# A change to a kernel

A Trainium2 kernel in raw Bass. Each change is traced through the code before it is run; then its result is given, and at the end why.

## The inputs

From the reference program:

~~~python
D_MODEL = 1024
BATCH = 1
SEQ = 1024
DEPTH = 2
RET_HEADS = 4
RET_QK_DIM = 256
RET_V_DIM = 512
RET_CHUNK = 128
RET_IN = 2 * RET_HEADS * RET_QK_DIM + 2 * RET_HEADS * RET_V_DIM
ATT_Q_HEADS = 16
ATT_KV_HEADS = 4
ATT_GROUP = ATT_Q_HEADS // ATT_KV_HEADS
ATT_HEAD_DIM = 64
WINDOW = 128
ATT_IN = (ATT_Q_HEADS + 2 * ATT_KV_HEADS) * ATT_HEAD_DIM
D_FF = 4 * D_MODEL
N_MIXERS = 2
N_RET_LAYERS = (DEPTH + 1) // 2
N_ATT_LAYERS = DEPTH // 2
EPS = 1e-6
NEG_INF = -1e30
kernel_name = "hybrid_retention_swa_sink_alibi_encoder"
_drawn_inputs = setup_inputs
def setup_inputs(seed: int = 0) -> dict:
    key = jax.random.key(seed)
    ks = jax.random.split(key, 16)
    f32 = jnp.float32
    def w(k, shape, fan_in):
        return jax.random.normal(k, shape, f32) * (fan_in ** -0.5)
    def gain(k):
        return 1.0 + 0.05 * jax.random.normal(k, (DEPTH, D_MODEL), f32)
    base = jnp.log1p(-jnp.exp2(-5.0 - jnp.arange(RET_HEADS, dtype=f32)))
    return {
        "x": jax.random.normal(ks[0], (BATCH, SEQ, D_MODEL), f32),
        "w_in_ret": w(ks[1], (N_RET_LAYERS, D_MODEL, RET_IN), D_MODEL),
        "w_out_ret": w(ks[2], (N_RET_LAYERS, RET_HEADS * RET_V_DIM, D_MODEL), RET_HEADS * RET_V_DIM),
        "log_decay_fwd": base[None] * (1.0 + 0.05 * jax.random.normal(ks[3], (N_RET_LAYERS, RET_HEADS), f32)),
        "log_decay_bwd": base[None] * (1.0 + 0.05 * jax.random.normal(ks[4], (N_RET_LAYERS, RET_HEADS), f32)),
        "w_in_attn": w(ks[5], (N_ATT_LAYERS, D_MODEL, ATT_IN), D_MODEL),
        "w_out_attn": w(ks[6], (N_ATT_LAYERS, ATT_Q_HEADS * ATT_HEAD_DIM, D_MODEL), ATT_Q_HEADS * ATT_HEAD_DIM),
        "sink_logits": 0.5 * jax.random.normal(ks[7], (N_ATT_LAYERS, ATT_Q_HEADS), f32),
        "g_pre_mix": gain(ks[8]),
        "g_post_mix": gain(ks[9]),
        "g_pre_mlp": gain(ks[10]),
        "g_post_mlp": gain(ks[11]),
        "w_up": w(ks[12], (DEPTH, D_MODEL, D_FF), D_MODEL),
        "w_down": w(ks[13], (DEPTH, D_FF, D_MODEL), D_FF),
    }
def setup_inputs(seed=0):
    import zlib
    import numpy as np
    out = dict(_drawn_inputs(seed))
    spreads = {}
    factors = {'sink_logits': 7.537}
    for name, (base, spread) in spreads.items():
        noise = np.random.default_rng([zlib.crc32(name.encode()), seed]).standard_normal(out[name].shape)
        drawn = base * np.exp(spread * noise) if base else spread * noise
        out[name] = __import__('jax').numpy.asarray(drawn.astype(out[name].dtype))
    for name, factor in factors.items():
        out[name] = (out[name] * factor).astype(out[name].dtype)
    return out
~~~

## The kernel

This version passes the check below. Parts that the changes do not touch are left out, as marked.

~~~python
import concourse.bass as bass
from concourse import mybir
P = 128
D = 1024
T = 1024
KT = D // P
TB = T // P
HALF = 512
RH, DK, DV = 4, 256, 512
NQ, NV = RH * DK, RH * DV
AH, AG, HD = 16, 4, 64
FF = 4 * D
EPS = 1e-6
BIG = 1e30
RAW = 2
WS = 4
UNIT = 1024
CR = 4
R_UNITS, R_PROJ, R_SCORE, R_OUT = 16, 24, 18, 8
G_UNITS, G_OUT = 4, 16
TAIL = 24
M_PROJ = 4
A_UNITS, A_CORE, A_SCORE = 6, 16, 64
# ... lines 24 to 29 stand in the diff
    b = {}
    def at(name):
        b[name] = (unit, proj, score, out, ff)
# ... lines 33 to 39 left out
    at("O1"); unit += N_O1 * G_UNITS; out += (N_O1 - 2) * G_OUT + TAIL
    at("E3"); score += 16
    at("M1"); unit += N_M * G_UNITS; proj += N_M * M_PROJ; out += (N_M - 2) * G_OUT + TAIL; ff += N_M * M_PROJ
# ... lines 43 to 48 stand in the diff
    def __call__(self, ins):
        ins.then_inc(self.sem, 1)
        self.n += 1
        self.eng.wait_ge(self.sem, self.base + self.n)
    def enter(self, i, stride):
        self.start, self.stride, self.base = self.n, stride, i * stride
# ... lines 55 to 57 left out
def build(nc, x, w_in_ret, w_out_ret, log_decay_fwd, log_decay_bwd, w_in_attn, w_out_attn, sink_logits,
          g_pre_mix, g_post_mix, g_pre_mlp, g_post_mlp, w_up, w_down, out):
    f32, f32r, f16, i32 = mybir.dt.float32, mybir.dt.float32r, mybir.dt.float16, mybir.dt.int32
    ACT, ALU, AX = mybir.ActivationFunctionType, mybir.AluOpType, mybir.AxisListType
    at = [(nc.sbuf_base + 63) // 64 * 64]
    def sb(name, shape, dt, offset=None):
        size = 4
        for s in shape[1:]:
            size *= s
        size = (size // 2 if dt == f16 else size) + 31 & -32
        if offset is None:
            offset, at[0] = at[0], at[0] + size
        assert offset + size <= nc.sbuf_usable_end, (name, offset + size, nc.sbuf_usable_end)
        return nc.alloc_sbuf_tensor_at(name, shape, dt, offset=offset)
    hT = [sb("hT_hi", [P, KT, T], f32r), sb("hT_lo", [P, KT, T], f32r)]
    w_raw = sb("w_raw", [P, RAW, UNIT], f32)
    w_split = [sb("w_hi", [P, WS, UNIT], f32r), sb("w_lo", [P, WS, UNIT], f32r)]
    ident = sb("ident", [P, P], f32)
# ... lines 76 to 79 left out
    decay = sb("decay", [P, 2, RH], f32)
    decay_now = sb("decay_now", [P, 2], f32)
    slope = sb("slope", [P, AH], f32)
# ... lines 83 to 92 stand in the diff
    arena = (at[0] + 63) // 64 * 64
    at[0] = arena
    r_qT = [sb("r_qT_hi", [P, 2, T], f32r), sb("r_qT_lo", [P, 2, T], f32r)]
    r_kT = [sb("r_kT_hi", [P, 2, T], f32r), sb("r_kT_lo", [P, 2, T], f32r)]
    r_v = [sb("r_v_hi", [P, TB, DV], f32r), sb("r_v_lo", [P, TB, DV], f32r)]
    MASK = 2 * T - P
    dist16 = sb("dist16", [P, MASK], f16)
    r_aT = [sb("r_aT_hi", [P, 2, HALF], f32r), sb("r_aT_lo", [P, 2, HALF], f32r)]
    mask = sb("mask", [P, MASK], f32)
    r_am = sb("r_am", [P, 2, HALF], f32)
    r_os = sb("r_os", [P, 4, HALF], f32)
    r_e = sb("r_e", [P, HALF], f32)
    r_sd = sb("r_sd", [P, HALF], f32)
    dist_i = sb("dist_i", [P, MASK], i32, offset=arena)
    at[0] = arena
    aT = [sb("aT_hi", [P, 2, 2, T], f32r), sb("aT_lo", [P, 2, 2, T], f32r)]
    y = sb("y", [P, TB, D], f32)
    relu = sb("relu", [P, 2, HALF], f32)
    relu_sq = sb("relu_sq", [P, 2, HALF], f32)
    squares = relu_sq[:, :, :].rearrange("p a t -> p (a t)")
    xt = sb("xt", [P, 3, D], f32)
    xn = sb("xn", [P, 2, D], f32)
    gain_post = sb("gain_post", [P, D], f32)
    gain_pre = sb("gain_pre", [P, D], f32)
    at[0] = arena
# ... lines 118 to 130 stand in the diff
    x_out = [None, x_mid[0], x_mid[1], x_mid[2], out[0]]
    post = [None, g_post_mix[0], g_post_mlp[0], g_post_mix[1], g_post_mlp[1]]
    pre = [g_pre_mix[0], g_pre_mlp[0], g_pre_mix[1], g_pre_mlp[1], None]
    sem = nc.alloc_semaphore
    raw_loaded = [sem(f"raw_loaded{i}") for i in range(RAW)]
    unit_hi = sem("unit_hi")
    unit_split = sem("unit_split")
    proj_done, proj_free = sem("proj_done"), sem("proj_free")
    score_done, score_free = sem("score_done"), sem("score_free")
    out_done, out_free = sem("out_done"), sem("out_free")
    proj_hi = sem("proj_hi")
    consts = sem("consts")
    params = sem("params")
# ... lines 144 to 165 left out
    max_ready = sem("max_ready")
    exp_ready = sem("exp_ready")
    inv_ready = sem("inv_ready")
    p_ready = sem("p_ready")
    attn_done, attn_free = sem("attn_done"), sem("attn_free")
    attn_out = [sem(f"attn_out{i}") for i in range(2)]
    credited = [unit_split, proj_done, proj_free, score_done, score_free, out_done, out_free,
                aT_hi_ready, aT_ready, pv_done, attn_done, attn_free, p_ready, sq_ready]
    def part(k, n=P):
        return slice(k * n, (k + 1) * n)
    def cut(pair, *idx):
# ... lines 177 to 182 stand in the diff
        @block.sync
        def _(sp):
            for s in credited:
# ... lines 186 to 188 left out
            def load(n, slot, dst, src):
                sp.wait_ge(unit_split, CR + n - RAW + 1)
                sp.dma_start(dst, src).then_inc(raw_loaded[slot], 16)
# ... lines 192 to 210 left out
            def load_outputs(phase, groups, w, stored, each):
                n0 = BASE[phase][0]
                with sp.Fori(0, groups // 2) as i:
                    stores = sp.snap(i * each + (16 + each))
                    slot_free = sp.snap(i * (2 * G_UNITS) + (n0 + CR - RAW + 1))
                    for st in stored:
                        sp.wait_ge(st, stores)
# ... lines 218 to 227 stand in the diff
                down = w_down[layer]
                for u in range(2):
                    load(n0 + u, u, by_column(u), up[:, :, part(u)])
# ... lines 231 to 255 left out
        def _(pool):
            pool.memset(ident[:, :], 0.0).then_inc(consts, 1)
            pool.wait_ge(consts, 1)
            pool.affine_select(out=ident[:, :], in_=ident[:, :], compare_op=ALU.not_equal, fill=1.0, base=0,
                               pattern=[[-1, P]], channel_multiplier=1).then_inc(consts, 1)
            pool.memset(ones[:, :], 1.0).then_inc(consts, 1)
            pool.memset(eps_t[:, :], EPS).then_inc(consts, 1)
            for i in range(AH):
                pool.memset(slope[:, i:i + 1], -2.0 ** (-8.0 * (i + 1) / AH)).then_inc(consts, 1)
            pool.iota(dist_i[:, :], pattern=[[1, MASK]], base=-(T - P), channel_multiplier=-1).then_inc(consts, 1)
            pool.iota(a_iota[:, :], pattern=[[1, 3 * P]], base=-P, channel_multiplier=-1).then_inc(consts, 1)
            pool.wait_ge(consts, 6 + AH)
            def cut_unit(slot, loaded, dst, n):
                pool.wait_ge(raw_loaded[slot], loaded)
                raw = w_raw[:, slot, :]
                pool.tensor_tensor(dst[0], raw, one.broadcast_to([P, UNIT]), ALU.mult).then_inc(unit_hi, 1)
                pool.wait_ge(unit_hi, n + 1)
                pool.tensor_tensor(dst[1], raw, dst[0].bitcast(f32), ALU.subtract).then_inc(unit_split, 1)
            with pool.Fori(0, RH) as h:
                for i in range(R_UNITS):
                    free_at = {0: -3, 1: -2, 2: -1, 3: 0, 4: 2, 5: 4, 6: 6, 7: 8}.get(i, 16 if i < 12 else 17 + i - 12)
# ... lines 277 to 299 stand in the diff
                    pool.wait_ge(x_loaded[s], 16 * (e * (3, 3, 2)[s] + tb // 3 + 1))
                    pool.wait_ge(z_ready, (e - 1) * TB + tb + 1)
# ... lines 302 to 309 stand in the diff
                add_residual(e, {3: lambda: first(0), 5: lambda: first(1)})
                pool.wait_ge(out_done, CR + o0)
                for u in range(2):
                    cut_unit(u, loaded0 + 32, wslot(2 + u, slice(None)), n0 + 2 + u)
                pool.wait_ge(proj_done, CR + p0 + M_PROJ)
                for u in range(2):
                    cut_unit(u, loaded0 + 48, wslot(u, slice(None)), n0 + 4 + u)
                with pool.Fori(1, N_M - 1) as g:
                    for u in range(2):
                        pool.wait_ge(proj_done, g * M_PROJ + (CR + p0 + 3 + u))
                        cut_unit(u, g * 32 + (loaded0 + 32), wslot(2 + u, slice(None)), g * G_UNITS + (n0 + 2 + u))
                    for u in range(2):
                        pool.wait_ge(out_done, g * G_OUT + (CR + o0))
                        cut_unit(u, g * 32 + (loaded0 + 48), wslot(u, slice(None)), g * G_UNITS + (n0 + 4 + u))
                g = N_M - 1
# ... lines 325 to 338 stand in the diff
                else:
                    pool.wait_ge(out_done, CR + o0 - 8 * (j < 2))
                cut_unit(j % RAW, loaded0 + 80 * gp + 32 * (j // RAW + 1), wslot(j, slice(None)), n0 + gp * A_UNITS + j)
            add_residual(2, {3: lambda: cut_q(0, 0), 5: lambda: cut_q(0, 1)})
            for gp in range(2):
# ... lines 344 to 346 left out
                for u in range(2):
                    pool.wait_ge(proj_done, CR + p0 + gp * A_PROJ + 2 * (u + 1))
                    cut_unit(u, loaded0 + 80 * gp + 80, wslot(u, slice(None)), n0 + gp * A_UNITS + 4 + u)
# ... lines 350 to 366 stand in the diff
            def mm3(dst, stat, mov, first, last):
                pe.matmul(dst, stat[0], mov[0], start=first, stop=False)
                pe.matmul(dst, stat[0], mov[1], start=False, stop=False)
                return pe.matmul(dst, stat[1], mov[0], start=False, stop=last)
            def unit_ready(n):
                pe.wait_ge(unit_split, n + (CR + 1))
            def transpose_norm(phase, tb):
                s0 = BASE[phase][2]
                pe.wait_ge(xn_ready, int(phase[1]) * TB + tb + 1)
                for j in range(2):
                    pe.wait_ge(score_free, CR + s0 + 2 * tb + j - 1)
                    for k in range(4):
                        mm = pe.transpose(score_bank[j][:, part(k)], xn[:, tb % 2, part(4 * j + k)], ident[:, :])
                    mm.then_inc(score_done, 1)
            def hT_ready(phase, halves):
                pe.wait_ge(score_free, CR + BASE[phase][2] + 8 * halves)
            def project(slot, th, bank, free):
                pe.wait_ge(proj_free, free)
# ... lines 385 to 391 stand in the diff
            _, p0, s0, o0, _ = BASE["R"]
            with pe.Fori(0, RH) as h:
                n, pj, sj = h * R_UNITS, h * R_PROJ + (CR + p0), h * R_SCORE + (CR + s0)
# ... lines 395 to 398 left out
                for b in range(TB):
                    pe.wait_ge(proj_free, pj + (8 + b - 1))
                    for k in range(KT):
                        if b == 0 and k % 2 == 0:
                            unit_ready(n + (4 + k // 2))
                        mm = mm3(proj_bank[b % 2][:, :], cut(hT, k, part(b)), wslot(k // 2, part(k % 2, HALF)),
# ... lines 405 to 407 left out
                    def scores(b):
                        j = 9 * th + b
                        if th == 0 and b == 0:
                            pe.wait_ge(proj_free, pj + 8)
                        pe.wait_ge(score_free, sj + (j - 1))
                        for k in range(2):
                            mm = mm3(score_bank[j % 2][:, :], cut(r_kT, k, part(b)), cut(r_qT, k, part(th, HALF)),
                                     k == 0, k == 1)
                        mm.then_inc(score_done, 1)
                    def values(b):
                        if th == 0 and b == 0:
                            pe.wait_ge(proj_free, pj + 16)
                        pe.wait_ge(aT_ready, h * 16 + (CR + 8 * th + b + 1))
                        for dt in range(4):
                            if b == 0:
                                pe.wait_ge(out_free, h * 8 + (CR + o0 + 4 * th + dt - 3))
                            mm = mm3(out_bank[dt][:, :], cut(r_v, b, part(dt)), cut(r_aT, b % 2), b == 0, b == TB - 1)
                            if b == TB - 1:
                                mm.then_inc(out_done, 1)
                        if b < TB - 1:
                            mm.then_inc(pv_done, 1)
# ... lines 429 to 514 left out
            n0, p0, s0, _, _ = BASE["A"]
            with pe.Fori(0, 2) as gp:
                n, pj, sj = gp * A_UNITS + n0, gp * A_PROJ + (CR + p0), gp * A_SCORE + (CR + s0)
# ... lines 518 to 522 left out
                for b in range(TB):
                    pe.wait_ge(proj_free, pj + (10 + b - 1))
                    for k in range(KT):
# ... lines 526 to 561 stand in the diff
            mlp("M1", "E3", "E4")
        @block.scalar
# ... lines 564 to 572 stand in the diff
                    act.wait_ge(x_stored[s], 16 * x_stores[s])
                act.dma_start(xt[:, s, :], x_in[e][part(tb), :]).then_inc(x_loaded[s], 16)
                x_loads[s] += 1
            def norm(e):
                phase = f"E{e}"
                s0, o0 = BASE[phase][2], BASE[phase][3]
                for i, g in enumerate((post[e], pre[e])):
                    if g is not None:
# ... lines 581 to 586 stand in the diff
                        act.wait_ge(out_free, CR + o0 - 16 + 2 * (tb + 1))
                        step(act.activation(squares, y[:, tb, :], ACT.Square, scale=D ** -0.5,
                                            accum_out=stats[:, 0, tb:tb + 1]))
# ... lines 590 to 599 left out
                    if 0 <= tb < TB:
                        if e:
                            act.wait_ge(x_new, (e - 1) * TB + tb + 1)
                            act.dma_start(x_out[e][part(tb), :], xt[:, tb % 3, :]).then_inc(x_stored[tb % 3], 16)
                            x_stores[tb % 3] += 1
# ... lines 605 to 611 stand in the diff
                            act.activation(stats[:, 3, tb:tb + 1], stats[:, 2, tb:tb + 1], ACT.Sqrt, bias=eps_t[:, :]) \
                               .then_inc(std_x, 1)
                    if 1 <= st < TB - 1:
                        if e < 4 and st >= 2:
                            act.wait_ge(xn_ready, e * TB + st - 1)
# ... lines 617 to 621 left out
            _, p0, s0, o0, _ = BASE["R"]
# ... lines 623 to 661 left out
            def mlp(phase):
                _, p0, _, o0, f0 = BASE[phase]
                def group(g, par):
                    for j in range(4):
# ... lines 666 to 668 left out
                        act.activation(relu[:, j % 2, :], proj_bank[j % 2][:, :], ACT.Relu).then_inc(proj_free, 1)
                        if j == 0:
                            act.wait_ge(out_done, g * G_OUT + (CR + o0 - G_OUT))
                        act.wait_ge(proj_free, g * M_PROJ + (CR + p0 + j + 1))
                        act.activation(aT[0][:, par, u, part(th, HALF)], relu[:, j % 2, :], ACT.Square).then_inc(ff_hi, 1)
                group(0, 0)
                with act.Fori(0, N_M // 2 - 1) as i:
# ... lines 676 to 681 stand in the diff
            _, p0, s0, _, _ = BASE["A"]
            with act.Fori(0, 2) as gp:
                pj, cj = gp * A_PROJ + (CR + p0), gp * A_CORE
                for j in range(18):
                    act.wait_ge(proj_done, pj + (j + 1))
                    src = proj_bank[j % 2]
                    if j < 8:
                        act.activation(a_qT[0][:, j // 2, part(j % 2, HALF)], src[:, :], ACT.Copy, scale=HD ** -0.5) \
                           .then_inc(proj_hi, 1)
                    elif j < 10:
                        act.activation(a_kT[0][:, part(j % 2, HALF)], src[:, :], ACT.Copy).then_inc(proj_hi, 1)
                    else:
# ... lines 694 to 732 stand in the diff
        @block.vector
        def _(dve):
            step = Steps(dve, dve_step)
            gains = [0]
            def minus(dst, src, hi, scale=None):
                if scale is None:
                    return dve.tensor_tensor(dst, src, hi.bitcast(f32), ALU.subtract)
                return dve.scalar_tensor_tensor(out=dst, in0=src, scalar=scale, in1=hi.bitcast(f32), op0=ALU.mult,
                                                op1=ALU.subtract)
            def add_tile(first_job, j, tb, first=False):
                dst, src = y[:, tb, part(j % 2, HALF)], out_bank[j % 4][:, :]
# ... lines 744 to 752 left out
            def norm(e):
                phase = f"E{e}"
                s0, o0 = BASE[phase][2], BASE[phase][3]
                tail = CR + o0 - TAIL
                gains[0] += 16 * ((post[e] is not None) + (pre[e] is not None))
                if e:
                    dve.wait_ge(out_free, tail)
                    for j in range(8):
                        add_tile(tail, j, 4 + j // 2)
                    dve.wait_ge(out_free, tail + 8)
                for st in range(TB + 3):
                    tb = st
                    if e and tb < TB:
                        add_tile(tail, 8 + 2 * tb, tb)
                        add_tile(tail, 9 + 2 * tb, tb)
                    tb = st - 3
                    if e < 4 and 0 <= tb < TB:
                        for j in range(2):
                            dve.wait_ge(hT_hi_ready, e * 2 * TB + 2 * tb + j + 1)
                            four = slice(4 * j, 4 * j + 4)
                            minus(hT[1][:, four, part(tb)], score_bank[j][:, :].rearrange("p (k t) -> p k t", k=4),
                                  hT[0][:, four, part(tb)]).then_inc(score_free, 1)
                    tb = st
                    if e and tb < TB:
                        dve.wait_ge(std_y, (e - 1) * TB + tb + 1)
                        step(dve.reciprocal(stats[:, 4, tb:tb + 1], stats[:, 1, tb:tb + 1]))
                        if tb == 0:
                            dve.wait_ge(gains_loaded, gains[0])
                        dve.scalar_tensor_tensor(out=y[:, tb, :], in0=y[:, tb, :], scalar=stats[:, 4, tb:tb + 1],
                                                 in1=gain_post[:, :], op0=ALU.mult, op1=ALU.mult).then_inc(z_ready, 1)
                    tb = st - 1
                    if e < 4 and 0 <= tb < TB:
                        dve.wait_ge(std_x, e * TB + tb + 1)
                        step(dve.reciprocal(stats[:, 5, tb:tb + 1], stats[:, 3, tb:tb + 1]))
                        if e == 0 and tb == 0:
                            dve.wait_ge(gains_loaded, gains[0])
# ... lines 789 to 799 stand in the diff
                step.enter(h, 1 + 4 + 2 * (1 + 1 + 4))
                pj, sj = h * R_PROJ + (CR + p0), h * R_SCORE + (CR + s0)
                step(dve.tensor_copy(decay_now[:, :].unsqueeze(2), decay[:, :, bass.ds(h, 1)]))
                for j in range(8):
                    pair, u, th = (r_qT, r_kT)[j // 4], j // 2 % 2, j % 2
                    dve.wait_ge(proj_hi, h * 16 + (j + 1))
                    dst = cut(pair, u, part(th, HALF))
# ... lines 807 to 877 left out
            _, p0, s0, _, _ = BASE["A"]
            h0 = 16 * RH
            step(dve.tensor_copy(a_dist[:, :], a_iota[:, :]))
            step(dve.tensor_scalar(a_far[:, :], a_dist[:, :], -1.0, None, ALU.mult))
            step(dve.tensor_tensor(a_dist[:, :], a_dist[:, :], a_far[:, :], ALU.max))
# ... lines 883 to 889 stand in the diff
                for j in range(18):
                    dve.wait_ge(proj_hi, gp * A_PROJ + (h0 + j + 1))
                    src = proj_bank[j % 2]
                    if j < 8:
                        dst = cut(a_qT, j // 2, part(j % 2, HALF))
                        minus(dst[1], src[:, :], dst[0], HD ** -0.5).then_inc(proj_free, 1)
                    elif j < 10:
                        dst = cut(a_kT, part(j % 2, HALF))
                        minus(dst[1], src[:, :], dst[0]).then_inc(proj_free, 1)
                    else:
                        dst = cut(a_v, j - 10, slice(None))
# ... lines 901 to 938 stand in the diff
            mlp("M1")
            norm(4)
_INS = ["x", "w_in_ret", "w_out_ret", "log_decay_fwd", "log_decay_bwd", "w_in_attn", "w_out_attn", "sink_logits",
        "g_pre_mix", "g_post_mix", "g_pre_mlp", "g_post_mlp", "w_up", "w_down"]
def kernel(**inputs):
# ... lines 944 to 948 left out
    for name in _INS:
        a = np.ascontiguousarray(inputs[name])
        arrays[f"in_{name}"] = a
        args.append(nc.dram_tensor(f"in_{name}", a.shape, mybir.dt.from_np(a.dtype), kind="ExternalInput").ap())
    args.append(nc.dram_tensor("result", (1, T, D), mybir.dt.float32, kind="ExternalOutput").ap())
# ... lines 954 to 956 left out
~~~

## The check

Each version is built for the chip and then run in the instruction-level simulator with its race detector on. The run must end, and the outputs must be finite and agree with the reference within bounds. A version can fail by a data race, a semaphore race, a deadlock, NaN or inf, wrong values, a read of memory that it has not written, or a refusal by the build. The simulator fills memory that was never written with NaN and refuses most reads of bytes that still belong to an earlier tile.

## Change 1, to the kernel above

~~~diff
--- before.py
+++ after.py
@@ -24,6 +24,7 @@
 A_BLOCKS = [[kb for kb in (b - 1, b, b + 1) if 0 <= kb < TB] for b in range(TB)]
 A_PT = 2 * sum(len(x) for x in A_BLOCKS)
 A_PROJ = 18 + A_PT
+A_PT_SLOTS = 5
 N_O0, N_O1, N_M = NV // (2 * P), D // (2 * P), FF // (2 * P)
 def bases():
     unit = proj = score = out = ff = 0
@@ -43,6 +44,8 @@
     at("E4")
     return b
 BASE = bases()
+def loads_before(phase):
+    return 16 * BASE[phase][0] // RAW + (2 * 2 * 16 if phase in ("O1", "M1") else 0)
 class Steps:
     def __init__(self, eng, sem):
         self.eng, self.sem, self.n, self.base = eng, sem, 0, 0
@@ -83,10 +86,7 @@
     slope_now = sb("slope_now", [P, 8], f32)
     sink = sb("sink", [P, AH], f32)
     sink_now = sb("sink_now", [P, 8], f32)
-    smax = sb("smax", [P, 2, 4], f32)
     nmax = sb("nmax", [P, 2, 4], f32)
-    sink_gap = sb("sink_gap", [P, 2, 4], f32)
-    sink_exp = sb("sink_exp", [P, 2, 4], f32)
     row_sum = sb("row_sum", [P, 2, 4], f32)
     row_inv = sb("row_inv", [P, 2, 4], f32)
     a_iota = sb("a_iota", [P, 3 * P], i32)
@@ -118,13 +118,14 @@
     a_qT = [sb("a_qT_hi", [P, 4, T], f32r), sb("a_qT_lo", [P, 4, T], f32r)]
     a_kT = [sb("a_kT_hi", [P, T], f32r), sb("a_kT_lo", [P, T], f32r)]
     a_v = [sb("a_v_hi", [P, TB, P], f32r), sb("a_v_lo", [P, TB, P], f32r)]
-    a_pT = [sb("a_pT_hi", [P, 4, HALF], f32r), sb("a_pT_lo", [P, 4, HALF], f32r)]
-    a_s = sb("a_s", [P, 4, 4, 3 * P], f32)
+    a_pT = [sb("a_pT_hi", [P, A_PT_SLOTS, HALF], f32r), sb("a_pT_lo", [P, A_PT_SLOTS, HALF], f32r)]
+    a_s = sb("a_s", [P, 4, 4, 1 + 3 * P], f32)
     a_out = sb("a_out", [P, 2, HALF], f32)
     a_dist = sb("a_dist", [P, 3 * P], f32)
     a_far = sb("a_far", [P, 3 * P], f32)
     banks = [nc.alloc_psum_tensor(f"bank{i}", [P, HALF], f32) for i in range(8)]
     score_bank, proj_bank, out_bank = banks[0:2], banks[2:4], banks[4:8]
+    attn_score_bank = banks[0:2] + banks[6:8]
     mix = nc.dram_tensor("mix", (NV, T), f32).ap()
     x_mid = [nc.dram_tensor(f"x_mid{i}", (T, D), f32).ap() for i in range(3)]
     x_in = [x[0], x[0], x_mid[0], x_mid[1], x_mid[2]]
@@ -177,6 +178,9 @@
         return [t[(slice(None), *idx)] for t in pair]
     def wslot(s, cols):
         return cut(w_split, s, cols)
+    def output_slot(phase, par, u):
+        k = u % 2
+        return cut(aT, par, k) if (u < 2) == (phase == "O0") else wslot(2 * par + k, slice(None))
     ATTN_STORES = 16 * (1 + A_CORE)
     block = nc.Block()
     with block:
@@ -218,10 +222,9 @@
                     sp.wait_ge(unit_split, slot_free)
                     for par in range(2):
                         n, row = i * (2 * G_UNITS) + (n0 + G_UNITS * par), i * (4 * P) + 2 * P * par
-                        for u in range(2):
-                            load(n + u, u, w_raw[:, u, :], mix[bass.ds(row + u * P, P), :])
-                        for u in range(2):
-                            load(n + (2 + u), u, w_raw[:, u, :], w[bass.ds(row + u * P, P), :])
+                        sources = (w, mix) if phase == "O1" else (mix, w)
+                        for u in range(4):
+                            load(n + u, u % RAW, w_raw[:, u % RAW, :], sources[u // 2][bass.ds(row + u % 2 * P, P), :])
             def load_mlp(phase, layer):
                 n0 = BASE[phase][0]
                 up = w_up[layer].rearrange("(k p) c -> p k c", p=P)
@@ -277,23 +280,21 @@
                     pool.wait_ge(proj_done, h * R_PROJ + (CR + free_at))
                     cut_unit(i % RAW, h * (16 * R_UNITS // RAW) + 16 * (i // RAW + 1), wslot(i % WS, slice(None)),
                              h * R_UNITS + i)
-            loaded0 = 16 * (RH * R_UNITS // RAW)
-            def cut_outputs(phase, groups, loaded0, first_waits):
-                n0, _, _, o0, _ = BASE[phase]
-                def pair(i, waits):
+            def cut_lo(slot, dst, n):
+                pool.wait_ge(unit_hi, n + 1)
+                pool.tensor_tensor(dst[1], w_raw[:, slot, :], dst[0].bitcast(f32), ALU.subtract).then_inc(unit_split, 1)
+            def cut_first_output(phase, u, wait):
+                pool.wait_ge(*wait)
+                cut_unit(u % RAW, loads_before(phase) + 16 * (u // RAW + 1), output_slot(phase, 0, u),
+                         BASE[phase][0] + u)
+            def cut_outputs(phase, groups):
+                n0 = BASE[phase][0]
+                for u in range(4):
+                    cut_lo(u % RAW, output_slot(phase, 1, u), n0 + G_UNITS + u)
+                with pool.Fori(1, groups // 2) as i:
                     for par in range(2):
                         for u in range(4):
-                            if waits is None:
-                                pool.wait_ge(out_done, i * (2 * G_OUT) + (CR + o0 + G_OUT * (par - 1)))
-                            else:
-                                pool.wait_ge(*waits[par][u])
-                            dst = cut(aT, par, u) if u < 2 else wslot(2 * par + u - 2, slice(None))
-                            cut_unit(u % RAW, i * 64 + (loaded0 + 32 * par + 16 * (u // RAW + 1)), dst,
-                                     i * (2 * G_UNITS) + (n0 + G_UNITS * par + u))
-                pair(0, first_waits)
-                with pool.Fori(1, groups // 2) as i:
-                    pair(i, None)
-                return loaded0 + 16 * (groups * G_UNITS // RAW)
+                            cut_lo(u % RAW, output_slot(phase, par, u), i * (2 * G_UNITS) + (n0 + G_UNITS * par + u))
             def add_residual(e, between):
                 for tb in range(TB):
                     s = tb % 3
@@ -302,8 +303,9 @@
                     pool.tensor_tensor(xt[:, s, :], xt[:, s, :], y[:, tb, :], ALU.add).then_inc(x_new, 1)
                     if tb in between:
                         between[tb]()
-            def cut_mlp(phase, e, loaded0):
+            def cut_mlp(phase, e):
                 n0, p0, _, o0, _ = BASE[phase]
+                loaded0 = loads_before(phase)
                 def first(u):
                     pool.wait_ge(out_done, CR + o0 - 8)
                     cut_unit(u, loaded0 + 16, wslot(u, slice(None)), n0 + u)
@@ -325,14 +327,14 @@
                 for u in range(2):
                     pool.wait_ge(proj_done, CR + p0 + g * M_PROJ + 3 + u)
                     cut_unit(u, loaded0 + 32 + 32 * g, wslot(2 + u, slice(None)), n0 + 2 + g * G_UNITS + u)
-                return loaded0 + 16 * (N_M * G_UNITS // RAW)
             p_end = CR + RH * R_PROJ
             scores_read = (score_done, CR + BASE["R"][2] + RH * R_SCORE - 1)
-            loaded0 = cut_outputs("O0", N_O0, loaded0, [
-                [scores_read, scores_read, (proj_done, p_end - 3), (proj_done, p_end - 2)],
-                [scores_read, scores_read, (proj_done, p_end - 1), (proj_done, p_end)]])
-            loaded0 = cut_mlp("M0", 1, loaded0)
+            for u, wait in enumerate([scores_read, scores_read, (proj_done, p_end - 3), (proj_done, p_end - 2)]):
+                cut_first_output("O0", u, wait)
+            cut_outputs("O0", N_O0)
+            cut_mlp("M0", 1)
             n0, p0, s0, o0, _ = BASE["A"]
+            loaded0 = loads_before("A")
             def cut_q(gp, j):
                 if gp:
                     pool.wait_ge(proj_done, CR + p0 + 18)
@@ -350,17 +352,17 @@
                 for c in range(A_CORE):
                     nk = len(A_BLOCKS[c // 2]) * P
                     pool.wait_ge(inv_ready, gp * A_CORE + c + 1)
-                    s = a_s[:, c % 4, :, 0:nk]
+                    s = a_s[:, c % 4, :, 1:1 + nk]
                     pool.tensor_tensor(s, s, row_inv[:, c % 2, :].unsqueeze(2).broadcast_to([P, 4, nk]), ALU.mult) \
                         .then_inc(p_ready, 1)
                     if gp == 0 and c in (2, 5, 8, 11):
                         cut_q(1, (c - 2) // 3)
-            loaded0 += 160
-            p_end = CR + p0 + 2 * A_PROJ - A_PT
-            scores_read = (score_done, CR + s0 + 2 * A_SCORE)
-            loaded0 = cut_outputs("O1", N_O1, loaded0, [
-                [scores_read, scores_read, (proj_done, p_end), (proj_done, p_end)]] * 2)
-            loaded0 = cut_mlp("M1", 3, loaded0)
+                    if gp == 1 and c in (8, 11):
+                        cut_first_output("O1", (c - 8) // 3, (proj_done, CR + p0 + A_PROJ + 18))
+            for u in (2, 3):
+                cut_first_output("O1", u, (score_done, CR + s0 + 2 * A_SCORE))
+            cut_outputs("O1", N_O1)
+            cut_mlp("M1", 3)
             add_residual(4, {})
         @block.tensor
         def _(pe):
@@ -385,7 +387,7 @@
                 for k in range(KT):
                     mm = mm3(proj_bank[bank][:, :], wslot(slot, part(k)), cut(hT, k, part(th, HALF)), k == 0, k == KT - 1)
                 mm.then_inc(proj_done, 1)
-            pe.wait_ge(consts, 6 + AH)
+            pe.wait_ge(consts, 4)
             for tb in range(TB):
                 transpose_norm("E0", tb)
             hT_ready("E0", 2)
@@ -526,36 +528,37 @@
                         mm = mm3(proj_bank[b % 2][:, 0:P], cut(hT, k, part(b)), wslot(1, part(k)), k == 0, k == KT - 1)
                     mm.then_inc(proj_done, 1)
                 pe.wait_ge(proj_free, pj + 18)
-                done = 0
-                for step in range(A_CORE + 3):
-                    c = step - 3
-                    if c >= 0:
+                starts = [sum(len(A_BLOCKS[c // 2]) for c in range(r)) for r in range(A_CORE)]
+                def scores(c, head):
+                    b, two = c // 2, c % 2
+                    blocks, j = A_BLOCKS[b], 4 * c + head
+                    rows = slice(HD * two, HD * two + HD)
+                    pe.wait_ge(score_free, sj + (j - 3))
+                    q = [t[rows, head, part(b)] for t in a_qT]
+                    k = [t[rows, blocks[0] * P:(blocks[-1] + 1) * P] for t in a_kT]
+                    mm3(attn_score_bank[j % 4][:, 0:len(blocks) * P], q, k, True, True).then_inc(score_done, 1)
+                def turn(c, i):
+                    if i == 0:
                         pe.wait_ge(p_ready, gp * A_CORE + (CR + c + 1))
-                        first = done
-                        for i in range(len(A_BLOCKS[c // 2])):
-                            j = 18 + done
-                            pe.wait_ge(proj_free, pj + (j - 1))
-                            for head in range(4):
-                                mm = pe.transpose(proj_bank[j % 2][:, part(head)], a_s[:, c % 4, head, part(i)],
-                                                  ident[:, :])
-                            mm.then_inc(proj_done, 1)
-                            done += 1
-                    if step < A_CORE:
-                        b, two = step // 2, step % 2
-                        blocks = A_BLOCKS[b]
-                        rows = slice(HD * two, HD * two + HD)
-                        for head in range(4):
-                            pe.wait_ge(score_free, sj + (4 * step + head - 1))
-                            q = [t[rows, head, part(b)] for t in a_qT]
-                            k = [t[rows, blocks[0] * P:(blocks[-1] + 1) * P] for t in a_kT]
-                            mm3(score_bank[head % 2][:, 0:len(blocks) * P], q, k, True, True).then_inc(score_done, 1)
-                    if c >= 0:
-                        pe.wait_ge(attn_free, gp * A_CORE + (CR + c - 3))
-                        blocks = A_BLOCKS[c // 2]
-                        for i, kb in enumerate(blocks):
-                            pe.wait_ge(proj_free, pj + (18 + first + i + 1))
-                            mm3(out_bank[c % 4][:, :], cut(a_v, kb, slice(None)), cut(a_pT, (first + i) % 4),
-                                i == 0, i == len(blocks) - 1).then_inc(attn_done, 1)
+                    j = 18 + starts[c] + i
+                    pe.wait_ge(proj_free, pj + (j - 1))
+                    for head in range(4):
+                        mm = pe.transpose(proj_bank[j % 2][:, part(head)],
+                                          a_s[:, c % 4, head, 1 + i * P:1 + (i + 1) * P], ident[:, :])
+                    mm.then_inc(proj_done, 1)
+                def values(c, i):
+                    blocks, d = A_BLOCKS[c // 2], starts[c] + i
+                    if i == 0:
+                        pe.wait_ge(attn_free, gp * A_CORE + (CR + c - 1))
+                    pe.wait_ge(proj_free, pj + (18 + d + 1))
+                    mm3(out_bank[c % 2][:, :], cut(a_v, blocks[i], slice(None)), cut(a_pT, d % A_PT_SLOTS),
+                        i == 0, i == len(blocks) - 1).then_inc(attn_done, 1)
+                for st in range(A_CORE + 4):
+                    for what, i in (("t", 0), ("s", 0), ("s", 1), ("v", 0), ("t", 1), ("s", 2), ("v", 1), ("t", 2),
+                                    ("s", 3), ("v", 2)):
+                        c = st - {"s": 0, "t": 3, "v": 4}[what]
+                        if 0 <= c < A_CORE and (what == "s" or i < len(A_BLOCKS[c // 2])):
+                            {"s": scores, "t": turn, "v": values}[what](c, i)
             pe.wait_ge(attn_free, CR + 2 * A_CORE)
             outputs("O1", N_O1, "E3", first_hidden("M1"))
             hT_ready("E3", 2)
@@ -564,9 +567,6 @@
         def _(act):
             step = Steps(act, act_step)
             x_loads, x_stores = [0] * 3, [0] * 3
-            act.dma_start(decay[:, 0, :], log_decay_fwd[0].partition_broadcast(P)).then_inc(params, 16)
-            act.dma_start(decay[:, 1, :], log_decay_bwd[0].partition_broadcast(P)).then_inc(params, 16)
-            act.dma_start(sink[:, :], sink_logits[0].partition_broadcast(P)).then_inc(params, 16)
             def load_x(e, tb):
                 s = tb % 3
                 if x_stores[s]:
@@ -581,6 +581,10 @@
                         act.dma_start((gain_post, gain_pre)[i][:, :], g.partition_broadcast(P)).then_inc(gains_loaded, 16)
                 load_x(e, 0)
                 load_x(e, 1)
+                if e == 0:
+                    act.dma_start(decay[:, 0, :], log_decay_fwd[0].partition_broadcast(P)).then_inc(params, 16)
+                    act.dma_start(decay[:, 1, :], log_decay_bwd[0].partition_broadcast(P)).then_inc(params, 16)
+                    act.dma_start(sink[:, :], sink_logits[0].partition_broadcast(P)).then_inc(params, 16)
                 for st in range(TB + 3):
                     tb = st
                     if e and tb < TB:
@@ -605,7 +609,7 @@
                         else:
                             act.wait_ge(x_loaded[tb % 3], 16 * (tb // 3 + 1))
                             if tb == 0:
-                                act.wait_ge(consts, 6 + AH)
+                                act.wait_ge(consts, 4)
                         if e < 4:
                             step(act.activation(squares, xt[:, tb % 3, :], ACT.Square, scale=D ** -0.5,
                                                 accum_out=stats[:, 2, tb:tb + 1]))
@@ -676,6 +680,23 @@
                     group(i * 2 + 1, 1)
                     group(i * 2 + 2, 0)
                 group(N_M - 1, 1)
+            def cut_hi(phase, groups, first_waits):
+                n0, _, _, o0, _ = BASE[phase]
+                loaded0 = loads_before(phase)
+                def unit(i, par, u):
+                    act.wait_ge(raw_loaded[u % RAW], i * 64 + (loaded0 + 32 * par + 16 * (u // RAW + 1)))
+                    act.activation(output_slot(phase, par, u)[0], w_raw[:, u % RAW, :], ACT.Copy).then_inc(unit_hi, 1)
+                for u in range(4):
+                    act.wait_ge(*first_waits[u])
+                    unit(0, 1, u)
+                with act.Fori(1, groups // 2) as i:
+                    for par in range(2):
+                        act.wait_ge(out_done, i * (2 * G_OUT) + (CR + o0 + G_OUT * (par - 1)))
+                        for u in range(4):
+                            unit(i, par, u)
+            p_end = CR + RH * R_PROJ
+            scores_read = (score_done, CR + BASE["R"][2] + RH * R_SCORE - 1)
+            cut_hi("O0", N_O0, [scores_read, scores_read, (proj_done, p_end - 1), (proj_done, p_end)])
             norm(1)
             mlp("M0")
             norm(2)
@@ -694,39 +715,45 @@
                         act.activation(a_v[0][:, j - 10, :], src[:, 0:P], ACT.Copy).then_inc(proj_hi, 1)
                 done = 0
                 ends = [0]
-                for st in range(A_CORE + 4):
-                    c = st - 1
-                    if 0 <= c < A_CORE:
-                        nk = len(A_BLOCKS[c // 2]) * P
-                        act.wait_ge(max_ready, cj + (c + 1))
-                        for head in range(4):
-                            s = a_s[:, c % 4, head, 0:nk]
-                            act.activation(s, s, ACT.Exp, bias=nmax[:, c % 2, head:head + 1],
-                                           accum_out=row_sum[:, c % 2, head:head + 1])
-                        act.activation(sink_exp[:, c % 2, :], sink_gap[:, c % 2, :], ACT.Exp).then_inc(exp_ready, 1)
-                    c = st - 3
-                    if 0 <= c < A_CORE:
-                        for i in range(len(A_BLOCKS[c // 2])):
+                for st in range(A_CORE + 5):
+                    for i in range(4):
+                        c = st - 3
+                        if 0 <= c < A_CORE and i < len(A_BLOCKS[c // 2]):
                             j = 18 + done
-                            act.wait_ge(attn_done, gp * A_PT + (CR + done - 3))
+                            act.wait_ge(attn_done, gp * A_PT + (CR + done - A_PT_SLOTS + 1))
                             act.wait_ge(proj_done, pj + (j + 1))
-                            act.activation(a_pT[0][:, done % 4, :], proj_bank[j % 2][:, :], ACT.Copy).then_inc(proj_hi, 1)
+                            act.activation(a_pT[0][:, done % A_PT_SLOTS, :], proj_bank[j % 2][:, :], ACT.Copy) \
+                               .then_inc(proj_hi, 1)
                             done += 1
-                        ends.append(done)
-                    c = st - 4
-                    if 0 <= c < A_CORE:
-                        b, two = c // 2, c % 2
-                        rows = slice(HD * two, HD * two + HD)
-                        act.wait_ge(attn_done, gp * A_PT + (CR + ends[c + 1]))
-                        act.wait_ge(attn_out[c % 2], gp * (8 * A_CORE) + 16 * (1 + c // 2))
-                        act.activation(a_out[rows, c % 2, :], out_bank[c % 4][rows, :], ACT.Copy).then_inc(attn_free, 1)
-                        act.wait_ge(attn_free, cj + (CR + c + 1))
-                        act.dma_start(mix[bass.ds(gp * (8 * HD) + 4 * HD * two, 4 * HD), part(b)]
-                                      .rearrange("(j d) t -> d j t", d=HD),
-                                      a_out[rows, c % 2, :].rearrange("d (j t) -> d j t", j=4)) \
-                           .then_inc(attn_out[c % 2], 16)
+                            if i == len(A_BLOCKS[c // 2]) - 1:
+                                ends.append(done)
+                        c = st - 5
+                        if 0 <= c < A_CORE and i == 0:
+                            b, two = c // 2, c % 2
+                            rows = slice(HD * two, HD * two + HD)
+                            act.wait_ge(attn_done, gp * A_PT + (CR + ends[c + 1]))
+                            act.wait_ge(attn_out[c % 2], gp * (8 * A_CORE) + 16 * (1 + c // 2))
+                            act.activation(a_out[rows, c % 2, :], out_bank[c % 2][rows, :], ACT.Copy) \
+                               .then_inc(attn_free, 1)
+                            act.wait_ge(attn_free, cj + (CR + c + 1))
+                            act.dma_start(mix[bass.ds(gp * (8 * HD) + 4 * HD * two, 4 * HD), part(b)]
+                                          .rearrange("(j d) t -> d j t", d=HD),
+                                          a_out[rows, c % 2, :].rearrange("d (j t) -> d j t", j=4)) \
+                               .then_inc(attn_out[c % 2], 16)
+                        c = st - 1
+                        if 0 <= c < A_CORE:
+                            if i == 0:
+                                act.wait_ge(max_ready, cj + (c + 1))
+                            s = a_s[:, c % 4, i, 0:1 + len(A_BLOCKS[c // 2]) * P]
+                            ins = act.activation(s, s, ACT.Exp, bias=nmax[:, c % 2, i:i + 1],
+                                                 accum_out=row_sum[:, c % 2, i:i + 1])
+                            if i == 3:
+                                ins.then_inc(exp_ready, 1)
             for s in attn_out:
                 act.wait_ge(s, ATTN_STORES)
+            q_read = (proj_done, CR + p0 + A_PROJ + 18)
+            scores_read = (score_done, CR + s0 + 2 * A_SCORE)
+            cut_hi("O1", N_O1, [q_read, q_read, scores_read, scores_read])
             norm(3)
             mlp("M1")
             norm(4)
@@ -789,11 +816,11 @@
                         dve.scalar_tensor_tensor(out=xn[:, tb % 2, :], in0=xt[:, tb % 3, :],
                                                  scalar=stats[:, 5, tb:tb + 1], in1=gain_pre[:, :], op0=ALU.mult,
                                                  op1=ALU.mult).then_inc(xn_ready, 1)
+            norm(0)
             dve.wait_ge(consts, 6 + AH)
             dve.tensor_copy(dist16[:, :], dist_i[:, :])
             dve.wait_ge(params, 48)
             step(dve.tensor_scalar(decay[:, 1, :], decay[:, 1, :], -1.0, None, ALU.mult))
-            norm(0)
             _, p0, s0, o0, _ = BASE["R"]
             PIECE = MASK // 4
             with dve.Fori(0, RH) as h:
@@ -883,7 +910,7 @@
             step(dve.tensor_scalar(a_far[:, :], a_dist[:, :], float(P), BIG, ALU.is_gt, ALU.mult))
             step(dve.tensor_tensor(a_dist[:, :], a_dist[:, :], a_far[:, :], ALU.add))
             with dve.Fori(0, 2) as gp:
-                step.enter(gp, 1 + 4 * A_CORE)
+                step.enter(gp, 1)
                 pj, sj, cj = gp * A_PROJ + (CR + p0), gp * A_SCORE + (CR + s0), gp * A_CORE
                 dve.tensor_copy(slope_now[:, :], slope[:, bass.ds(gp * 8, 8)])
                 step(dve.tensor_copy(sink_now[:, :], sink[:, bass.ds(gp * 8, 8)]))
@@ -901,38 +928,32 @@
                         minus(dst[1], src[:, 0:P], dst[0]).then_inc(proj_free, 1)
                 done = 0
                 for st in range(A_CORE + 3):
-                    c = st - 3
-                    if c >= 0:
-                        for i in range(len(A_BLOCKS[c // 2])):
-                            dve.wait_ge(proj_hi, gp * A_PROJ + (h0 + 18 + done + 1))
-                            dst = cut(a_pT, done % 4)
-                            minus(dst[1], proj_bank[done % 2][:, :], dst[0]).then_inc(proj_free, 1)
-                            done += 1
                     if st < A_CORE:
                         b, two = st // 2, st % 2
                         blocks = A_BLOCKS[b]
                         nk, left = len(blocks) * P, (blocks[0] - b + 1) * P
-                        heads = slice(4 * two, 4 * two + 4)
-                        for head in range(4):
+                        dve.tensor_copy(a_s[:, st % 4, :, 0:1], sink_now[:, 4 * two:4 * two + 4].unsqueeze(2))
+                    for head in range(4):
+                        if st < A_CORE:
                             dve.wait_ge(score_done, sj + (4 * st + head + 1))
-                            dve.scalar_tensor_tensor(out=a_s[:, st % 4, head, 0:nk], in0=a_dist[:, left:left + nk],
+                            dve.scalar_tensor_tensor(out=a_s[:, st % 4, head, 1:1 + nk], in0=a_dist[:, left:left + nk],
                                                      scalar=slope_now[:, 4 * two + head:4 * two + head + 1],
-                                                     in1=score_bank[head % 2][:, 0:nk], op0=ALU.mult, op1=ALU.add) \
+                                                     in1=attn_score_bank[head][:, 0:nk], op0=ALU.mult, op1=ALU.add) \
                                .then_inc(score_free, 1)
+                        c = st - 3
+                        if c >= 0 and head < len(A_BLOCKS[c // 2]):
+                            dve.wait_ge(proj_hi, gp * A_PROJ + (h0 + 18 + done + 1))
+                            dst = cut(a_pT, done % A_PT_SLOTS)
+                            minus(dst[1], proj_bank[done % 2][:, :], dst[0]).then_inc(proj_free, 1)
+                            done += 1
+                    if st < A_CORE:
+                        dve.wait_ge(score_free, sj + (4 * st + 4))
+                        dve.tensor_reduce(nmax[:, st % 2, :], a_s[:, st % 4, :, 0:1 + nk], AX.X, ALU.max, negate=True) \
+                           .then_inc(max_ready, 1)
                     c = st - 1
                     if 0 <= c < A_CORE:
-                        k = c % 2
                         dve.wait_ge(exp_ready, cj + (c + 1))
-                        step(dve.tensor_tensor(row_sum[:, k, :], row_sum[:, k, :], sink_exp[:, k, :], ALU.add))
-                        dve.reciprocal(row_inv[:, k, :], row_sum[:, k, :]).then_inc(inv_ready, 1)
-                    if st < A_CORE:
-                        k = st % 2
-                        dve.wait_ge(score_free, sj + (4 * st + 4))
-                        step(dve.reduce_max(smax[:, k, :], a_s[:, st % 4, :, 0:nk], AX.X))
-                        step(dve.tensor_tensor(smax[:, k, :], smax[:, k, :], sink_now[:, heads], ALU.max))
-                        step(dve.tensor_scalar(nmax[:, k, :], smax[:, k, :], -1.0, None, ALU.mult))
-                        dve.tensor_tensor(sink_gap[:, k, :], sink_now[:, heads], nmax[:, k, :], ALU.add) \
-                           .then_inc(max_ready, 1)
+                        dve.reciprocal(row_inv[:, c % 2, :], row_sum[:, c % 2, :]).then_inc(inv_ready, 1)
             step.leave(2)
             outputs("O1", N_O1)
             norm(3)
~~~

### Trace

1. The hunks, in order.
- `A_PT_SLOTS = 5` and `loads_before` are new. `smax`, `sink_gap` and `sink_exp` go.
- `a_pT` grows to 5 slots. `a_s` gets 385 columns, with column 0 for the sink. `attn_score_bank` is banks 0, 1, 6, 7.
- `output_slot` chooses `aT` or `w_split`. O1 now loads `w` before `mix`.
- Pool: `cut_lo` and `cut_outputs` leave the hi halves to ACT. `unit_hi` gets increments from both engines.
- Pool attention: the slice moves to `1:1+nk`, and two O1 units are cut at c = 8 and 11.
- PE: `wait_ge(consts, 4)`, a new attention interleave, two output banks.
- ACT: params DMAs move into `norm(0)`, `cut_hi` is new, and the attention order changes.
- DVE: `norm(0)` moves ahead of the `dist16` copy. Attention drops four steps per core, and the sink enters as a score column.

2. Space. The attention arena is 32768 (`a_qT`) + 8192 + 8192 + 20480 (`a_pT`) + 24640 (`a_s`) + 4096 + 1536 + 1536 = 101440 bytes. The MLP arena is 32+32+4+4+12+8+4+4 KiB = 102400 bytes. The maximum is unchanged and the fixed part shrinks, so the build finds the same space.

3. Is `loads_before` right? For O0, `unit` is RH*R_UNITS = 64, giving 16*64/2 = 512 per slot, which equals the old `loaded0`, provided its parenthesis adds 0 for O0, as printed. For O1 and M1 it adds 64. The old code reached O1 with 512 + O0, M0 and A loads; pool's A code adds 80 per gp = 160 for 12 units, where 12 units at 8 each give 96. The difference is 64 = 2*2*16, extra loads in A. The constant agrees.

4. Do scores overwrite live banks? Head j uses `attn_score_bank[j % 4]` and waits `score_free` at `sj + j - 3`; with CR inside `sj`, j = 4 needs one release, j = 63 needs 60. Values use `out_bank[c % 2]`, banks 4 and 5, while scores use 6 and 7. `attn_free` at CR + c - 1 asks for core c-2 to be evacuated. Distinct banks, and each reuse waits.

5. Is `a_pT` reuse safe with five slots? ACT waits `attn_done` at CR + done - 4: done = 5 needs 1, so the matmul on block 0 has finished. DVE's lo write follows `proj_hi` from that same ACT copy. That closes.

6. The sink column: DVE writes `a_s[..., 0:1]` for st, then the four score columns, then waits `score_free` at `4*st+4` before `tensor_reduce`. The column-0 copy has four score instructions after it on the same engine, and `score_free` completions of later FIFO instructions cover it. The Trainium skill warns that a same-engine read after write needs a semaphore or an intervening op; both stand here. Slot reuse: st = 4 overwrites core 0, whose transposes PE did at step 3 before scores of core 4, and `score_done` covers that for the scores. The column-0 copy itself precedes that wait, but PE reads only columns from 1, and core 0's exp (ACT) was awaited through `exp_ready`. Pool multiplies only from column 1. Exp over column 0 gives exp(sink - max), so `row_sum` includes the sink. The arithmetic holds.

7. O1 early cuts. At gp = 1, c = 8, pool writes `wslot(0)` after `proj_done` A_PROJ + 18, past the k and v projections. The mix loads of the first pair need rows 0 to 511, stored at gp = 0. Units 2 and 3 land in `aT` over `a_qT`, after all scores. No cycle appears in those lines.

8. `unit_hi` now has two writers. Pool's first four output units use `cut_unit`, whose wait is `pool.wait_ge(unit_hi, n + 1)`. For unit n0+3 that is n0+4, reached by pool's own increment from n0+3. ACT's first `unit(0, 1, 0)` is unit n0+4: it waits `raw_loaded[0]`, whose load waits `unit_split` CR+n0+3, that is, unit n0+2 split. Nothing there requires pool's hi of n0+3. So ACT's increment can come first, and pool's wait can be met before its own hi write lands. The Trainium skill's GPSIMD page says Q7 cores are not ordered by program order, though this read stays in each core's own partitions. In time, pool is usually well ahead, but the printed waits leave this unordered. This is a possible semaphore race, at O0.

9. `consts` lowered to 4: the increments are ident memset, `affine_select`, ones, eps. PE needs ident and ACT needs eps, both within 4. The slope and iota readers on DVE still wait 6+AH. Params DMAs are now after the first x loads, and DVE still waits `params` 48.

10. The `norm(0)` move. Formerly DVE did `dve.tensor_copy(dist16[:, :], dist_i[:, :])` and then `norm(0)`. `dist_i` is `[P, 1920]` i32 at `offset=arena`, bytes 0 to 7679 of the arena. `r_qT_hi`, `[P, 2, 1024]` f32r, is allocated first in that arena, bytes 0 to 8191. So head 0's q projection overwrites `dist_i`. What orders the copy's read before that write?
- Old chain: copy, then `norm(0)` on DVE, whose last `minus` raises `score_free`; PE's `hT_ready("E0", 2)` waits for CR+16; PE projects; `proj_done`; ACT writes `r_qT_hi`. The copy was upstream of all.
- New chain: `norm(0)` ends, its last `minus` raises `score_free`, and only after it come `dve.wait_ge(consts, 6 + AH)` and the copy, which carries no increment. PE is released by the `minus` alone.

11. Run the first jobs of head 0. j = 0 needs `proj_free` of the credited value only, and j = 1 likewise; two proj banks exist. ACT's hi copy of j = 0 goes to `r_qT_hi[:, 0, 0:512]`, bytes 0 to 2047; j = 1 goes to bytes 2048 to 4095. DVE's copy reads bytes 0 to 7679. From j = 2 on, PE needs DVE's `minus` of j = 0, after the copy, so those are ordered. For j = 0 and 1 the DVE side first appears at `dve.wait_ge(proj_hi, h * 16 + (j + 1))`, where DVE waits for ACT, not the reverse. ACT's own R lines are left out; in the printed flow no edge from the copy to ACT's first two writes exists. The projection takes long enough that values may come out right, yet the two accesses have no ordering.

12. Does `dist16` itself collide with norm's tiles? It sits at 64 KiB to 67.75 KiB, under `relu`, while `norm(0)` uses `relu_sq` at 68 KiB, `xt` and `xn`. No overlap, so the move harms only `dist_i`.

13. Weighing. The attention rewrite, slots and counts hold. Two orderings are lost: `dist_i` read against `r_qT_hi` write at the start of head 0, and the shared `unit_hi` at O0. The first is met earlier and involves accesses that no printed wait orders on any schedule. The forecast is a data race on the arena's first 4 KiB, with the semaphore race as the second candidate.

Verdict before the run: it fails with a data race (chance of passing: 17 in 100).

### Result

The version failed with a data race.

~~~text
RaceCondition: Single-core race (core 0)
WRITE(r_qT_hi_68) without proper synchronization with prior op READ(dist_i_82) which is DVE instruction #33, but this WRITE is only synchronized with DVE instructions through #32.
Prior Instruction I-9168 : DVE TensorCopy wait:S[consts]>=22 out=[dt.float16@dist16_74_set:[[1920, 128], [1, 1920]]] in=[dt.int32@dist_i_82_set:[[1920, 128], [1, 1920]]] 
Current Instruction I-7243 : ACT Activation wait:S[proj_done]>=R[Activation_tmp_7240] out=[dt.float32r@r_qT_hi_68_set:[[2048, 128], [1, 512]]] in=[dt.float32@bank2_set:[[512, 128], [1, 512]], 0, 1, 0] func=ActivationFunctionType.Copy  update:S[proj_hi]++1
~~~

## Trying a fix

Steps 10 and 11 found it: DVE #33 is the unincremented `dist16` copy; ACT's write is ordered only through #32. PE must wait for that copy, leaving `norm(0)` early. Step 8's `unit_hi` slip, shared by O0 and O1, is mended in `cut_hi`.

~~~diff
--- before.py
+++ after.py
@@ -393,4 +393,5 @@
             hT_ready("E0", 2)
             _, p0, s0, o0, _ = BASE["R"]
+            pe.wait_ge(consts, 7 + AH)
             with pe.Fori(0, RH) as h:
                 n, pj, sj = h * R_UNITS, h * R_PROJ + (CR + p0), h * R_SCORE + (CR + s0)
@@ -687,4 +688,5 @@
                     act.wait_ge(raw_loaded[u % RAW], i * 64 + (loaded0 + 32 * par + 16 * (u // RAW + 1)))
                     act.activation(output_slot(phase, par, u)[0], w_raw[:, u % RAW, :], ACT.Copy).then_inc(unit_hi, 1)
+                act.wait_ge(unit_hi, n0 + G_UNITS)
                 for u in range(4):
                     act.wait_ge(*first_waits[u])
@@ -819,5 +821,5 @@
             norm(0)
             dve.wait_ge(consts, 6 + AH)
-            dve.tensor_copy(dist16[:, :], dist_i[:, :])
+            dve.tensor_copy(dist16[:, :], dist_i[:, :]).then_inc(consts, 1)
             dve.wait_ge(params, 48)
             step(dve.tensor_scalar(decay[:, 1, :], decay[:, 1, :], -1.0, None, ALU.mult))
~~~

The copy raises `consts` to 23 after its own wait for 22, so every projection, and through `proj_done` every write of `r_qT_hi`, follows it. ACT's first `unit_hi` increment follows pool's four. Neither wait closes a cycle: `norm(0)` needs only earlier PE work, and pool's first four units need no later ACT work. The remaining risk is a hidden fault in the rewritten attention or in left-out lines. Chance of passing: 82 in 100.

The patched version passed the check.

The run confirms that the patched version has no race on `dist_i` and none other that the check found; it was not run on a chip. The patch cures the fault and keeps `norm(0)` early. It gives up the overlap of the copy with projection jobs 0 and 1. A wait in ACT before its first `r_qT_hi` write would also do. No run tested the `cut_hi` wait alone, so its need rests on the code and not on a run.

## Why change 1 failed

The deciding rule is the message's and that of the Trainium skill's overview: engines synchronize only through semaphores, and unsynced access to the same memory is a real hazard. Before the change the copy stood ahead of `norm(0)`, so the `minus` that released PE through `score_free` covered it as well. A chip lacks this edge too, so corrupted decay distances are possible there; how often is not run.

The trace in hindsight. Steps 10 and 11 decided it, and both hold: the copy fell behind the `minus` that releases PE. Step 11 rested partly on left-out lines, the `proj_free` values given to `project` and ACT's retention code; the message settles that ACT's write lacks the edge. Step 8's second fault was not shown by a run, as the check stopped earlier. The code supports it: ACT's unit n0+4 needs only `unit_split` CR+n0+3, so its increment of `unit_hi` could meet Pool's wait for n0+4. That increment was ordered neither after Pool's wait nor after all the increments that the wait counts, since nothing put it after Pool's increment of n0+3; the patched version puts it after Pool's first four units' increments, at O0 and at O1. Step 8's "usually well ahead" was a guess.

To carry over. When a block that signals another engine moves ahead of an instruction, check whether that instruction was ordered only by the block's later signals, and whether the other engine's work touches the memory of its operands, under another name too.
